# A change to a kernel

A Trainium2 kernel in raw Bass. Each change is traced through the code before it is run; then its result is given, and at the end why.

## The inputs

From the reference program:

~~~python
D_MODEL = 1024
BATCH = 1
SEQ = 512
DEPTH = 1
DEC_BATCH = 8
DEC_SEQ = 8
PAST_LEN = 2048
PAGE_SIZE = 128
SSM_WIDTH = D_MODEL // 2
SSM_GROUP = 16
SSM_GROUPS = SSM_WIDTH // SSM_GROUP
SSM_STATE = 64
DT_MIN = 0.001
DT_MAX = 0.1
SWA_HEADS = 8
SWA_KV_HEADS = 2
SWA_REP = SWA_HEADS // SWA_KV_HEADS
SWA_HEAD_DIM = 64
SWA_WIDTH = SWA_HEADS * SWA_HEAD_DIM
SWA_KV_WIDTH = SWA_KV_HEADS * SWA_HEAD_DIM
WINDOW = 128
REL_BUCKETS = 32
REL_MAX_DIST = 128
MEM_TOKENS = 256
MEM_HEADS = 4
MEM_HEAD_DIM = 128
MEM_WIDTH = MEM_HEADS * MEM_HEAD_DIM
N_BRANCHES = 3
IN_SPLITS = (SSM_WIDTH, SWA_WIDTH, SWA_KV_WIDTH, SWA_KV_WIDTH, MEM_WIDTH)
IN_COLS = sum(IN_SPLITS) + N_BRANCHES * D_MODEL
N_EXPERT_GROUPS = 4
EXPERTS_PER_GROUP = 8
N_EXPERTS = N_EXPERT_GROUPS * EXPERTS_PER_GROUP
TOP_K_IN_GROUP = 2
D_EXPERT = D_MODEL // 4
EPS = 1e-6
NEG_INF = -1e30
kernel_name = 'hybrid_s5_swa_sink_memx_hmoe_step'
~~~

The reference program's inputs, by name, type and shape:

~~~text
x_prompt: float32 [1, 512, 1024]
x_sample: float32 [8, 8, 1024]
cache_swa_k: float32 [1, 8, 128, 2, 64]
cache_swa_v: float32 [1, 8, 128, 2, 64]
state_ssm_re: float32 [1, 8, 32, 64]
state_ssm_im: float32 [1, 8, 32, 64]
cache_mem_k: float32 [1, 8, 256, 4, 128]
cache_mem_v: float32 [1, 8, 256, 4, 128]
mem_prompt: float32 [1, 256, 1024]
norm1_g: float32 [1, 1024]
w_in: float32 [1, 1024, 4864]
lam_re: float32 [1, 32, 64]
lam_im: float32 [1, 32, 64]
log_dt: float32 [1, 32]
bm_re: float32 [1, 32, 64, 16]
bm_im: float32 [1, 32, 64, 16]
cm_re: float32 [1, 32, 16, 64]
cm_im: float32 [1, 32, 16, 64]
d_skip: float32 [1, 512]
w_glu: float32 [1, 512, 512]
b_glu: float32 [1, 512]
sinks: float32 [1, 8]
rel_table: float32 [32, 8]
mem_norm_g: float32 [1, 1024]
w_mem_kv: float32 [1, 1024, 1024]
w_br_ssm: float32 [1, 512, 1024]
w_br_swa: float32 [1, 512, 1024]
w_br_mem: float32 [1, 512, 1024]
w_out: float32 [1, 1024, 1024]
norm2_g: float32 [1, 1024]
w_rg: float32 [1, 1024, 4]
b_rg: float32 [1, 4]
w_rexp: float32 [1, 1024, 32]
b_rexp: float32 [1, 32]
w_e_gate: float32 [1, 32, 1024, 256]
w_e_up: float32 [1, 32, 1024, 256]
w_e_down: float32 [1, 32, 256, 1024]
final_norm_g: float32 [1024]
~~~

## The kernel

This version passes the check below. Parts that the changes do not touch are left out, as marked.

~~~python
from contextlib import ExitStack
import concourse.bass as bass
from concourse import mybir
F32 = mybir.dt.float32
U32 = mybir.dt.uint32
I32 = mybir.dt.int32
ALU = mybir.AluOpType
ACT = mybir.ActivationFunctionType
AX = mybir.AxisListType.X
P = 128
D = 1024
KT = D // P
NP_, NB, NQ = 512, 8, 8
T = NP_ + NB * NQ
TT = 5
ROWS = [128, 128, 128, 128, 64]
TH = T // 2
G, CH, ST = 32, 16, 64
L = 8
NC = T // L
# ... lines 21 to 24 left out
NE, DE = 32, 256
PAIRS = 2 * T
RB = 64
OVER = 20
BLK = NE + OVER
NPAIR, NPAIR_ALL = NE // 2, BLK // 2
NOROW = 4096
# ... lines 32 to 34 left out
EPS = 1e-6
TWO_PI_A, TWO_PI_B, TWO_PI_C = 6.28125, 0.0019354820251464844, -1.7484555314695172e-07
MAGIC = 12582912.0
O_W = 0
O_X = 8192
O_TH = 12800
O_Z = 17408
O_O = 19712
O_H = O_Z
O_Q = 24320
# ... lines 45 to 49 left out
O_ONE = 31488
O_SM = 31616
O_PW = 32640
# ... lines 53 to 61 left out
A_VT, A_Y, A_UC, A_TAIL = O_A, O_A + 4096, O_A + 8704, O_A + 12800
A_US = A_TAIL
A_KS = A_TAIL + 2560
A_S = A_TAIL
# ... lines 66 to 77 left out
M_G2, M_GF, M_WR, M_BR = O_TH, O_TH + 1024, O_TH + 2048, O_TH + 2336
M_R = O_TH + 2372
M_XG, M_XGT = 22528, 24576
M_THE, M_HID, M_HT, M_YO = 26624, 27136, 27648, 28160
M_IDX = 30208
M_JUNK = O_PW
# ... lines 84 to 87 left out
def plan_chunks():
    chunks = []
    for first, end in ((0, NPAIR), (NPAIR, NPAIR_ALL)):
        for i in range(first, end + 1):
            chunks += [("gu", i, h, x) for h in range(2) for x in range(2)] if i < end else []
            chunks += [("d", i - 1, 0, x) for x in range(2)] if i > first else []
    return chunks
# ... lines 95 to 112 stand in the diff
    jobs += [f"q{m}" for m in range(4)] + [f"K{i}" for i in range(8)]
    jobs += [f"VT{i}" for i in range(4)] + [f"U{i}" for i in range(4)] + [f"B{i}" for i in range(4)]
    jobs += [f"g0{d}" for d in range(8)] + [f"qm{m}" for m in range(4)] + [f"Y{i}" for i in range(4)]
    jobs += [f"g{j}" for j in range(EARLY)]
# ... lines 117 to 119 left out
    jobs += ["S0"]
    for i in range(n + 1):
        jobs += [f"S{i + 1}"] if i + 1 < n else []
        jobs += [f"O{i - 1}"] if i >= 1 else []
# ... lines 124 to 131 stand in the diff
PIECES += [f"p{j}" for j in range(EARLY)]
for _j in range(EARLY, 16):
    PIECES += [f"p{_j}"] + ([f"g{_j + 3}a", f"g{_j + 3}b"] if _j + 3 < 16 else [])
# ... lines 135 to 145 left out
def build(nc, small, ssm, h0, xT, x, memT, wstream, wexp, bias, sbias, skT, sv, mkT, mv, cache_k, cache_v,
          const, rows, wr, out_y, out_kvp, out_mem, out_sk, out_sv, out_ssm):
    u_d = nc.dram_tensor("u_rows", [T, 512], F32)
    k_d = nc.dram_tensor("k_pad", [G, CH, 240], F32)
# ... lines 150 to 156 stand in the diff
            for i, (start, end) in enumerate(REGIONS):
                tensors.append(stack.enter_context(nc.sbuf_tensor(f"{name}{i}", [P, end - start], dtype)))
        return tensors
    sb = regions("sb", F32)
    with ExitStack() as ctx:
        def sem(name):
            return ctx.enter_context(nc.semaphore(name))
        ps = [ctx.enter_context(nc.psum_tensor(f"ps{i}", [P, 1024], F32)) for i in range(4)]
        def view(tensors, off, dims, p0=0, pn=P):
# ... lines 166 to 170 left out
        def at(off, *dims, p0=0, pn=P):
            return view(sb, off, dims, p0, pn)
        def pat(i, off, *dims, p0=0, pn=P):
            return bass.AP(ps[i], p0 * 1024 + off, [[1024, pn]] + [[s, n] for s, n in dims])
        ident = at(O_ID, (1, 128))
        ps_ready = sem("ps_ready")
        ps_free = [sem(f"ps_free{i}") for i in range(4)]
        vec_step, act_step, pool_step = sem("vec_step"), sem("act_step"), sem("pool_step")
# ... lines 179 to 185 stand in the diff
        exp_ssm, trig, ang_ready, par_ready = sem("exp_ssm"), sem("trig"), sem("ang_ready"), sem("par_ready")
        zero_set, y_built, vt_built = sem("zero_set"), sem("y_built"), sem("vt_built")
        ks_sb, vt_sb, ug_sb, b_sb = sem("ks_sb"), sem("vt_sb"), sem("ug_sb"), sem("b_sb")
        scan, scanned = sem("scan"), sem("scanned")
        yc_sb, gelu_in, gelu_th, zc_ready, z_sb = sem("yc_sb"), sem("gelu_in"), sem("gelu_th"), sem("zc_ready"), sem("z_sb")
        qm_sb, memn, memsq, mkv_sb, kmT_sb, thg_sb, zz_ready = (sem(n) for n in (
            "qm_sb", "memn", "memsq", "mkv_sb", "kmT_sb", "thg_sb", "zz_ready"))
        qz_ready, qzs_ready = sem("qz_ready"), sem("qzs_ready")
        stat_ready, exp_ready, p_ready, pt_ready, o_sb = (sem(n) for n in (
# ... lines 195 to 205 stand in the diff
        y_ld = [sem(f"y_ld{i}") for i in range(TT)]
        ew_ready = [sem(f"ew_ready{i}") for i in range(NSLOT)]
        ew_used = sem("ew_used")
        xg_ready = [sem(f"xg_ready{i}") for i in range(2)]
        y_sent = [sem(f"y_sent{i}") for i in range(2)]
        xt_ps, xT_sb, gu_ps, th_ready, hid_ready, hT_ps, hT_sb, y_ps, y_copied = (
            sem(n) for n in ("xt_ps", "xT_sb", "gu_ps", "th_ready", "hid_ready", "hT_ps", "hT_sb", "y_ps", "y_copied"))
        ssf, y_sum, y_done = sem("ssf"), sem("y_sum"), sem("y_done")
        out_st = sem("out_st")
        block = ctx.enter_context(nc.Block())
        def pair(job):
            return J[job] % 4
        def filled(eng, job):
            eng.wait_ge(ps_ready, J[job] + 1)
        def free_count(job):
            return J[job] // 4 + 1
        def wait_pos(eng, sem_, count):
            if count > 0:
                eng.wait_ge(sem_, count)
# ... lines 225 to 231 stand in the diff
                self.eng, self.step, self.count, self.last = eng, step, {}, None
            def do(self, ins, to=None, value=None):
                to = self.step if to is None else to
                ins.then_inc(to, 1)
                self.count[id(to)] = self.count.get(id(to), 0) + 1
                self.last = (to, self.count[id(to)] if value is None else value)
            def free(self, ins, job):
                self.do(ins, ps_free[pair(job)], free_count(job))
            def settle(self):
                self.eng.wait_ge(*self.last)
        @block.sync
        def _(sp):
            sp.wait_ge(ld["xT1"], 16)
            for s in range(RING):
                sp.dma_start(at(O_W + s * WB, (1, WB)), wstream[s]).then_inc(w_ready[s], 16)
            with sp.Fori(1, NBLOCKS // RING) as r:
                for s in range(RING):
                    sp.wait_ge(w_used, r * RING + (s + 1 - RING))
# ... lines 250 to 278 left out
        def _(pe):
            blocks_taken = [0]
            def take(job):
                if J[job] >= 4:
                    pe.wait_ge(ps_free[pair(job)], J[job] // 4)
            def weights():
                b = blocks_taken[0]
                blocks_taken[0] += 1
                pe.wait_ge(w_ready[b % RING], 16 * (b // RING + 1))
                return O_W + (b % RING) * WB
            owed = []
# ... lines 290 to 293 left out
            def mm(*a, **kw):
                return signed(nc.tensor.matmul(*a, **kw))
# ... lines 296 to 305 left out
            def rows_of(job, off, w, wn, n, src, t, kts=KT, wstep=None, srcw=T):
                wstep = wn if wstep is None else wstep
                R = ROWS[t]
                for kt in range(kts):
                    if job == "u0" and off == 0:
                        pe.wait_ge(xn_ready, kt + 1)
                    last = mm(pat(pair(job), off, (1, n), pn=R), at(src + kt * srcw + t * 128, (1, R)),
                              at(w + kt * wstep, (1, n)), start=(kt == 0), stop=(kt == kts - 1))
                return last
# ... lines 315 to 394 left out
            for i in range(4):
                take(f"Y{i}")
                for n in range(8):
                    g = 8 * i + n
                    dst = pat(pair(f"Y{i}"), n * 128, (1, 128), pn=NC)
# ... lines 400 to 498 left out
            def outputs(n):
# ... lines 500 to 515 left out
                elif kind == "ws":
                    pe.wait_ge(ld["svn"], 16)
                    pe.wait_ge(svn_ready, 16)
                    for kv in range(2):
                        for bb in range(NB):
                            dst = pat(p, kv * 256 + bb * 32, (1, 32), pn=64)
                            col = (kv * 2 + bb // 4) * 128 + (bb % 4) * 32
# ... lines 523 to 546 left out
            def piece(name):
# ... lines 548 to 557 left out
                else:
                    src = {"c": O_Z, "p": O_O + n // 8 * 2304}[kind]
# ... lines 560 to 583 left out
                    piece(q)
                if n < n_units:
                    turn(n)
# ... lines 587 to 598 stand in the diff
                take(f"x2T{t}")
                for kt in range(KT):
# ... lines 601 to 629 stand in the diff
                return SLOTS_E[n % NSLOT]
            def turn_rows(i):
                pe.wait_ge(xg_ready[i % 2], 16 * (i // 2 + 1))
# ... lines 633 to 681 left out
            def pairs(i0, i1):
                turn_rows(i0)
                for i in range(i0, i1):
                    body(i, first=(i == i0), last=(i == i1 - 1))
                turn_hidden(i1 - 1)
# ... lines 687 to 692 stand in the diff
            c = Chain(act, act_step)
            fn = nc.scalar.activation
            for i in range(2):
                act.dma_start(at(O_X + i * 4 * T, (1, 4 * T)), xT[:, i * 4 * T:(i + 1) * 4 * T]).then_inc(ld[f"xT{i}"], 16)
            act.dma_start(at(O_SM, (1, N_SMALL)), small).then_inc(ld["small"], 16)
            act.dma_start(at(O_TH, (1, 2048)), ssm).then_inc(ld["ssm"], 16)
            act.dma_start(at(O_ID, (1, 128)), const[:, 0:128]).then_inc(ld["const"], 16)
            act.wait_ge(ld["small"], 16)
            fn(at(O_SM + S_T, (1, 32)), at(O_SM + S_LD, (1, 32)), ACT.Exp).then_inc(exp_ssm, 1)
            for i in range(2):
                act.wait_ge(ld[f"xT{i}"], 16)
                fn(at(A_Y + i * 4 * T, (1, 4 * T)), at(O_X + i * 4 * T, (1, 4 * T)), ACT.Square).then_inc(x_sq, 1)
            act.wait_ge(ang_ready, 1)
            fn(at(O_SM + S_T + 32, (1, 32)), at(O_SM + S_T + 64, (1, 32)), ACT.Exp).then_inc(exp_ssm, 1)
            fn(at(O_SM + S_T + 96, (1, 64)), at(O_SM + S_T + 160, (1, 64)), ACT.Sin).then_inc(trig, 1)
            roots = [0]
            def root(ap):
                roots[0] += 1
                act.wait_ge(ms_ready, roots[0])
                fn(ap, ap, ACT.Sqrt).then_inc(root_ready, 1)
# ... lines 713 to 718 left out
            for t in range(TT):
                R = ROWS[t]
                copy_out(f"u{t}", at(A_US + t * 512, (1, 512), pn=R), pat(pair(f"u{t}"), 0, (1, 512), pn=R), u_sb)
            for t in range(TT):
                R = ROWS[t]
# ... lines 724 to 742 left out
            def early_gate(j):
                job = f"g{j}"
                filled(act, job)
                c.free(fn(at(O_UG + j * T, (TH, 2), (1, TH)), pat(pair(job), 0, (512, 2), (1, TH)), ACT.Tanh, scale=0.5), job)
            for i in range(4):
# ... lines 748 to 750 left out
                fn(at(A_GL + (i % 2) * 1024, (1, 1024), pn=NC), at(A_GL + (i % 2) * 1024, (1, 1024), pn=NC), ACT.Tanh,
                   scale=0.7978845608028654).then_inc(gelu_th, 1)
# ... lines 753 to 774 left out
            for m in range(4):
                filled(act, f"G{m}")
                c.free(fn(at(A_THG + m * T, (TH, 2), (1, TH)), pat(pair(f"G{m}"), 0, (512, 2), (1, TH)), ACT.Tanh, scale=0.5,
                          bias=at(O_SM + S_BG + m, (1, 1))), f"G{m}")
# ... lines 779 to 782 left out
            def exponentials(n):
# ... lines 784 to 788 left out
                if kind in ("w", "ws"):
                    keys = 136 if kind == "ws" else (256 if a else 128)
                    for m in range(4):
                        fn(at(sc + m * 256, (1, keys)), at(sc + m * 256, (1, keys)), ACT.Exp,
                           bias=at(stat(n, 1) + m, (1, 1)), accum_out=at(stat(n, 3) + m, (1, 1)))
                    fn(at(stat(n, 4), (1, 4)), at(stat(n, 2), (1, 4)), ACT.Exp).then_inc(exp_ready, 1)
                else:
                    for m in range(4 if kind == "m" else 1):
                        ins = fn(at(sc + m * 256, (1, 256)), pat(pair(f"S{n}"), m * 256, (1, 256)), ACT.Exp, scale=MEM_SCALE,
                                 bias=at(stat(n, 1) + m, (1, 1)), accum_out=at(stat(n, 3) + m, (1, 1)))
# ... lines 799 to 835 left out
            def gate_half(name):
# ... lines 837 to 841 left out
                if half:
                    act.wait_ge(*c.last)
                    act.sem_inc(gate_sb, 1)
# ... lines 845 to 856 left out
            def copy_x2T(t):
                R = ROWS[t]
                if t >= 2:
# ... lines 860 to 873 stand in the diff
            fn(at(R_ED, (1, 5)), at(R_ED, (1, 5)), ACT.Exp).then_inc(gate_e, 1)
            def rows_turned(i):
                act.wait_ge(xt_ps, i + 1)
                wait_pos(act, gu_ps, i - 1)
                fn(at(M_XGT + (i % 2) * 1024, (1, 1024)), pat(0, 0, (1, 1024)), ACT.Copy).then_inc(xT_sb, 1)
            def hidden_turned(i):
                act.wait_ge(hT_ps, i + 1)
                wait_pos(act, y_ps, i - 1)
                fn(at(M_HT + (i % 2) * 256, (1, 256)), pat(2, 0, (1, 256)), ACT.Copy).then_inc(hT_sb, 1)
# ... lines 883 to 899 left out
            def square(t):
                R = ROWS[t]
# ... lines 902 to 904 left out
                fn(at(M_JUNK, (1, D), pn=R), at(O_H + t * D, (1, D), pn=R), ACT.Square,
                   accum_out=at(R_SS + 8 + t, (1, 1), pn=R)).then_inc(ssf, 1)
# ... lines 907 to 912 left out
        def _(dve):
# ... lines 914 to 917 left out
            def op(ins, settle=True):
                c.do(ins)
                if settle:
                    c.settle()
            roots = [0]
            def inverse(ap):
                c.settle()
                dve.sem_inc(ms_ready, 1)
                roots[0] += 1
                dve.wait_ge(root_ready, roots[0])
                op(v.reciprocal(ap, ap))
# ... lines 929 to 947 left out
            for kt in range(KT):
                ins = v.scalar_tensor_tensor(at(O_X + kt * T, (1, T)), at(O_X + kt * T, (1, T)),
# ... lines 950 to 1008 left out
            for hf in range(2):
                dims = ((144, 16), (CH, 9), (1, CH))
                g0 = 16 * hf
                dst = at(A_Y + g0 * 144, *dims)
# ... lines 1013 to 1084 left out
            def advance(src, dst, k):
# ... lines 1086 to 1091 left out
                for comp, term in ((0, 3), (1, 2)):
                    part = at(A_S + comp * CS + dst, (1, G))
# ... lines 1094 to 1099 left out
            for n in range(NB):
                src, dst = (64 + n) * G, (73 + n) * G
# ... lines 1102 to 1129 left out
            for kt in range(KT):
                ins = v.scalar_tensor_tensor(at(A_MK + kt * MEM, (1, MEM)), at(A_MK + kt * MEM, (1, MEM)),
# ... lines 1132 to 1134 left out
            ins = v.scalar_tensor_tensor(at(O_Z, (1, 4 * T)), at(A_THG, (1, 4 * T)), 1.0, at(O_Z, (1, 4 * T)), ALU.add, ALU.mult)
# ... lines 1136 to 1139 left out
            def maxima(n):
# ... lines 1141 to 1145 left out
                if kind in ("w", "ws"):
# ... lines 1147 to 1154 left out
                    else:
# ... lines 1156 to 1158 left out
                        for kv in range(2):
                            ins = v.scalar_tensor_tensor(at(sc + kv * 512, (256, 2), (1, keys)),
# ... lines 1161 to 1220 left out
            for n in range(n_units + 2):
# ... lines 1222 to 1230 left out
                if n + 1 < n_units and UNITS[n + 1] == ("ms", 0, 0):
                    filled(dve, f"S{n + 1}")
                    place(1)
                for q in pieces_at(n):
                    if q[0] != "g":
# ... lines 1236 to 1324 stand in the diff
                op(v.tensor_scalar(at(dst, (1, n)), at(dst, (1, n)), MAGIC, None, ALU.subtract))
            whole(nb, cnt, 32, 1)
# ... lines 1327 to 1367 stand in the diff
                th, hid = at(M_THE + (i % 2) * 256, (1, 256)), at(M_HID + (i % 2) * 256, (1, 256))
                v.scalar_tensor_tensor(th, th, 1.0, g, ALU.add, ALU.mult).then_inc(t_ready, 1)
                dve.wait_ge(t_ready, i + 1)
# ... lines 1371 to 1376 left out
            def pairs(i0, i1):
                for i in range(i0, i1):
                    hidden(i)
                    if i > i0:
                        result(i - 1)
# ... lines 1382 to 1387 stand in the diff
                h = at(O_H + t * D, (1, D), pn=R)
                dve.wait_ge(y_ld[t], 32)
                op(v.scalar_tensor_tensor(h, at(A_WG + t * 2048, (1, D), pn=R), at(R_W0 + t, (1, 1), pn=R), h, ALU.mult, ALU.add))
                c.do(v.scalar_tensor_tensor(h, at(A_WG + t * 2048 + D, (1, D), pn=R), at(R_W1 + t, (1, 1), pn=R), h,
                                            ALU.mult, ALU.add), y_sum)
            def finish(t):
                R = ROWS[t]
                h = at(O_H + t * D, (1, D), pn=R)
                ss = at(R_SS + 8 + t, (1, 1), pn=R)
# ... lines 1397 to 1406 left out
        def _(pool):
# ... lines 1408 to 1414 left out
            for t in range(TT):
                R = ROWS[t]
# ... lines 1417 to 1471 left out
            for t in range(TT):
                R = ROWS[t]
                filled(pool, ("c7", "c7", "p7", "p7", "p15")[t])
                pool.dma_start(at(O_H + t * D, (1, D), pn=R), x[t * 128:t * 128 + R, :]).then_inc(ld["x"], 16)
            pool.wait_ge(gate_used, 16)
# ... lines 1477 to 1506 stand in the diff
            def gather(i):
                wait_pos(pool, xt_ps, i - 1)
                pool.indirect_dma_start(
                    out=at(M_XG + (i % 2) * 1024, (1, D)), out_offset=None, in_=x2_d[:, :],
                    in_offset=bass.IndirectOffsetOnAxis(at(M_IDX + 128 + i, (1, 1)).bitcast(U32), 0),
# ... lines 1512 to 1518 left out
            def pairs(i0, i1):
# ... lines 1520 to 1525 left out
                        scatter(i - 1)
                scatter(i1 - 1)
                for s in range(2):
# ... lines 1529 to 1534 stand in the diff
                for k in range(2):
                    pool.dma_start(at(A_WG + t * 2048 + k * D, (1, D), pn=R),
                                   y_d[k * T + t * 128:k * T + t * 128 + R, :]).then_inc(y_ld[t], 16)
            for t in range(TT):
                R = ROWS[t]
# ... lines 1540 to 1545 left out
def kernel(**inputs):
# ... lines 1547 to 1551 left out
    cat, tile = np.concatenate, np.tile
# ... lines 1553 to 1570 left out
    at = np.cumsum([0, 512, 512, 256, 512])
    ar = np.arange
# ... lines 1573 to 1596 left out
    table = cat([a["rel_table"], np.full((1, 8), -1e30, f32)])
# ... lines 1598 to 1600 left out
    bias = biases(ar(P), ar(256)).transpose(0, 2, 1).reshape(P, -1)
    sb_ = biases(ar(NQ), ar(136)).transpose(0, 2, 1).reshape(NQ, 2, 4, 136)
    sbias = tile(sb_.transpose(2, 0, 1, 3).reshape(32, -1), (4, 1))
    ck, cv = (a[m][0].reshape(NB, P, P) for m in ("cache_swa_k", "cache_swa_v"))
    skT = ck.transpose(2, 0, 1)
# ... lines 1606 to 1613 stand in the diff
    ins = dict(small=small, ssm=ssm, h0=h0, xT=xT, x=x, memT=memT, wstream=wstream, wexp=wexp, bias=bias, sbias=sbias,
               skT=skT, sv=sv, mkT=mkT, mv=mv, cache_k=ck, cache_v=cv, const=const.astype(f32), rows=rows, wr=wr)
    outs = dict(out_y=(T, D), out_kvp=(P, 256), out_mem=(MEM, 1024), out_sk=(NB, P, P), out_sv=(NB, P, P),
                out_ssm=(P, 9 * G))
# ... lines 1618 to 1634 left out
~~~

## The check

Each version is built for the chip and then run in the instruction-level simulator with its race detector on. The run must end, and the outputs must be finite and agree with the reference within bounds. A version can fail by a data race, a semaphore race, a deadlock, NaN or inf, wrong values, a read of memory that it has not written, or a refusal by the build. The simulator fills memory that was never written with NaN and refuses most reads of bytes that still belong to an earlier tile. The race detector takes semaphore waits and drains, with what follows from them, as order. Queue order serves between TensorE's matmuls and transposes, except in the row-tile case below; on another engine it does not order a compute instruction's write after an earlier compute instruction's read, whatever the distance. It also counts as data races, when nothing orders them, two engines on one PSUM bank and 32-partition quadrant, reads included; two matmuls from different row tiles of one tiling mode into one bank and quadrant; and two Pool instructions in which different Q7 cores both read or both write the same 16 partitions, the cores being counted from each operand's start partition. A wait on an engine's compute instruction covers its earlier compute instructions. Most reads of SBUF or PSUM bytes last written under another tensor's name are refused, padding included.

## Change 1, to the kernel above

~~~diff
--- before.py
+++ after.py
@@ -95,18 +95,21 @@
 CHUNKS = plan_chunks()
 CHUNK_AT = {name: n for n, name in enumerate(CHUNKS)}
 N_MAIN = 6 * NPAIR
-C_TRI, C_IOTA, C_PF, C_NOROW, N_CONST = 128, 256, 288, 298, 298 + NPAIR_ALL
+C_TRI, C_IOTA, C_PF, N_CONST = 128, 256, 320, 330
 _at = [M_R]
 def _take(n):
     _at[0] += n
     return _at[0] - n
-R_TRI, R_IOTA, R_PF, R_NOROW = _take(128), _take(32), _take(10), _take(NPAIR_ALL)
+R_TRI, R_IOTA, R_PF = _take(128), _take(64), _take(10)
 R_LG, R_GP, R_GM, R_IX = _take(36 * TT), _take(8 * TT), _take(8 * TT), _take(8 * TT)
 R_GX, R_GE, R_OG, R_EP, R_EM, R_ED = _take(TT), _take(4 * TT), _take(4 * TT), _take(8 * TT), _take(8 * TT), _take(TT)
-R_EK, R_MK, R_M, R_TM = _take(2 * TT), _take(64 * TT), _take(32 * TT), _take(32 * OVER)
-R_RK, R_NB, R_RA, R_OB, R_FL, R_OV = _take(192), _take(96), _take(10), _take(10), _take(10), _take(10)
-R_SL, R_PI, R_W0, R_W1, R_SS, R_HB = _take(10), _take(10), _take(TT), _take(TT), _take(16), _take(10)
-R_MC = R_RK
+R_EK, R_MK, R_M, R_MC = _take(2 * TT), _take(64 * TT), _take(32 * TT), _take(32 * TT)
+R_TM = O_PW + 1024
+R_NB, R_RA, R_OB, R_FL, R_OV = _take(96), _take(10), _take(10), _take(10), _take(10)
+R_W0, R_W1, R_SS, R_EPS = _take(TT), _take(TT), _take(16), _take(1)
+R_RH, R_EV, R_TB = _take(256), _take(128), _take(64)
+R_BV, R_CNT = R_LG, R_TM
+assert 10 * OVER <= 36 * TT + 8 * TT
 assert _at[0] <= O_Z
 def plan_jobs():
     jobs = ["ssq"] + [f"u{t}" for t in range(TT)] + [f"kv{t}" for t in range(TT)] + ["kT"]
@@ -124,8 +127,11 @@
         jobs += pieces_at(i)
         jobs += [f"T{i}"] if i < n else []
     jobs += pieces_at(n + 1)
-    jobs += [f"w{b}{t}" for b in range(4) for t in range(TT)]
-    jobs += ["x2T0"] + [j for t in range(TT) for j in ([f"x2T{t + 1}"] if t + 1 < TT else []) + [f"lg{t}"]] + ["rk"]
+    for t in range(TT):
+        jobs += [f"w0{t}"] + ([f"rk{t - 2}"] if t >= 2 else []) + [f"w1{t}"]
+        jobs += ([f"x2T{t - 1}"] if t >= 1 else []) + ([f"tb{t - 2}"] if t >= 2 else [])
+        jobs += [f"w2{t}"] + ([f"lg{t - 1}"] if t >= 1 else []) + [f"w3{t}"]
+    jobs += [f"rk{TT - 2}", f"x2T{TT - 1}", f"tb{TT - 2}", f"lg{TT - 1}", f"rk{TT - 1}", f"tb{TT - 1}", "cnt"]
     return {j: i for i, j in enumerate(jobs)}
 EARLY = 4
 PIECES = [f"c{d}" for d in range(8)] + [f"g{j}{h}" for j in range(EARLY, EARLY + 3) for h in "ab"]
@@ -150,7 +156,6 @@
     kvs_d = nc.dram_tensor("kv_sample", [64, 256], F32)
     x2_d = nc.dram_tensor("xn2_rows", [T, D], F32)
     y_d = nc.dram_tensor("expert_rows", [PAIRS, D], F32)
-    tab_d = nc.dram_tensor("pair_table", [P * NPAIR_ALL, 1], U32)
     def regions(name, dtype):
         tensors = []
         with ExitStack() as stack:
@@ -179,7 +184,7 @@
         w_ready = [sem(f"w_ready{i}") for i in range(RING)]
         w_used = sem("w_used")
         ld = {n: sem("ld_" + n) for n in ("small", "ssm", "xT0", "xT1", "const", "h0", "memT", "bias", "samp", "svn", "uc", "T",
-                                          "x", "rows", "wr", "tab", "tb")}
+                                          "x", "rows", "wr")}
         x_sq, ones_set, xn_ready = sem("x_sq"), sem("ones_set"), sem("xn_ready")
         u_sb, kv_sb, kT_sb, q_sb = sem("u_sb"), sem("kv_sb"), sem("kT_sb"), sem("q_sb")
         u_out, kvs_out, kz_out = sem("u_out"), sem("kvs_out"), sem("kz_out")
@@ -195,11 +200,10 @@
             "stat_ready", "exp_ready", "p_ready", "pt_ready", "o_sb"))
         ldmk, ldmv = [sem("ldmk0"), sem("ldmk1")], [sem("ldmv0"), sem("ldmv1")]
         gate_sb, gate_used, h_ready = sem("gate_sb"), sem("gate_used"), sem("h_ready")
-        ss2, x2_ready, x2T_sb, lg_sb, gate_d, gate_e, m_onehot, rk_sb, slot_ready, tab_set, idx_ready = (
-            sem(n) for n in ("ss2", "x2_ready", "x2T_sb", "lg_sb", "gate_d", "gate_e", "m_onehot", "rk_sb",
-                             "slot_ready", "tab_set", "idx_ready"))
+        ss2, rt_ready, x2_ready, x2T_sb, gate_d, gate_e, m_onehot, oh_ready, idx_ready = (
+            sem(n) for n in ("ss2", "rt_ready", "x2_ready", "x2T_sb", "gate_d", "gate_e", "m_onehot", "oh_ready", "idx_ready"))
+        oh2_ready, tb2_ps, eps_set = sem("oh2_ready"), sem("tb2_ps"), sem("eps_set")
         xg_clear = sem("xg_clear")
-        scat = sem("scat")
         mk_used, mv_used, t_ready, svn_ready, up_sb, ms_ready, root_ready = sem("mk_used"), sem("mv_used"), sem("t_ready"), sem("svn_ready"), sem("up_sb"), sem("ms_ready"), sem("root_ready")
         k_out = [sem(f"k_out{i}") for i in range(4)]
         x2_out = [sem(f"x2_out{i}") for i in range(2)]
@@ -225,7 +229,7 @@
         def gate_slot(j):
             return O_UG + j * T if j < EARLY else O_PW + (j % 3) * T
         def overflow(eng):
-            eng.wait_ge(idx_ready, 1)
+            eng.wait_ge(idx_ready, 2)
             return eng.value_load(at(M_IDX + 256 + OVER, (1, 1), pn=1).bitcast(I32), min_val=0, max_val=OVER)
         class Chain:
             def __init__(self, eng, step):
@@ -587,12 +591,6 @@
             for q in pieces_at(n_units + 1):
                 piece(q)
             pe.wait_ge(gate_used, 16)
-            for b in range(4):
-                w = weights()
-                for t in range(TT):
-                    take(f"w{b}{t}")
-                    rows_of(f"w{b}{t}", 0, w, 256, 256, O_Q, t).then_inc(ps_ready, 1)
-                owed.append((w_used, 1))
             def turn_norm(t):
                 R = ROWS[t]
                 pe.wait_ge(x2_ready, t + 1)
@@ -601,29 +599,61 @@
                     last = turn_tile(pat(pair(f"x2T{t}"), kt * 128, (1, R)),
                                      at(M_X2 + (t % 2) * 1024 + kt * 128, (1, 128), pn=R), at(O_ID, (1, R), pn=R))
                 last.then_inc(ps_ready, 1)
-            pe.wait_ge(ld["wr"], 16)
-            turn_norm(0)
-            for t in range(TT):
-                R = ROWS[t]
-                if t + 1 < TT:
-                    turn_norm(t + 1)
+            def logits(t):
+                R = ROWS[t]
                 pe.wait_ge(x2T_sb, t + 1)
                 take(f"lg{t}")
                 for kt in range(KT):
                     last = mm(pat(pair(f"lg{t}"), 0, (1, 36), pn=R), at(M_X2T + (t % 2) * 1024 + kt * 128, (1, R)),
                               at(M_WR + kt * 36, (1, 36)), start=(kt == 0), stop=(kt == KT - 1))
                 last.then_inc(ps_ready, 1)
-            pe.wait_ge(m_onehot, 1)
-            take("rk")
-            p = pair("rk")
-            for t in range(TT + 1):
-                R = ROWS[t] if t < TT else 128
-                dst = pat(p, t * 32, (1, 32), pn=R)
+            def ranks(t):
+                R = ROWS[t]
+                pe.wait_ge(m_onehot, t + 1)
+                take(f"rk{t}")
+                dst = pat(pair(f"rk{t}"), 0, (1, 32), pn=R)
+                last = mm(dst, at(R_TRI, (1, R), pn=R), at(R_M + t * 32, (1, 32), pn=R), start=True, stop=(t == 0))
                 if t:
-                    last = mm(dst, at(O_ONE, (1, R)), at(R_MC + (t - 1) * 32, (1, 32)), start=True, stop=(t == TT))
-                if t < TT:
-                    last = mm(dst, at(R_TRI, (1, R), pn=R), at(R_M + t * 32, (1, 32), pn=R), start=(t == 0), stop=True)
-            last.then_inc(ps_ready, 1)
+                    last = mm(dst, at(O_ONE, (1, R)), at(R_MC + (t - 1) * 32, (1, 32)), start=False, stop=True)
+                last.then_inc(ps_ready, 1)
+            def table(t):
+                R = ROWS[t]
+                pe.wait_ge(oh_ready, t + 1)
+                take(f"tb{t}")
+                for x in range(2):
+                    for k in range(2):
+                        last = mm(pat(pair(f"tb{t}"), 0, (1, NPAIR), p0=RB * x, pn=RB),
+                                  at(R_RH + (t % 2) * 128 + k * RB, (1, RB), pn=R),
+                                  at(R_EV + (t % 2) * 64 + k * 32 + x, (2, NPAIR), pn=R), start=(k == 0), stop=(k == 1))
+                last.then_inc(ps_ready, 1)
+            pe.wait_ge(ld["wr"], 16)
+            w_out = [None] * 4
+            for t in range(TT):
+                for b in range(4):
+                    if t == 0:
+                        w_out[b] = weights()
+                    take(f"w{b}{t}")
+                    rows_of(f"w{b}{t}", 0, w_out[b], 256, 256, O_Q, t).then_inc(ps_ready, 1)
+                    if t == TT - 1:
+                        owed.append((w_used, 1))
+                    if b == 0 and t >= 2:
+                        ranks(t - 2)
+                    if b == 1 and t >= 1:
+                        turn_norm(t - 1)
+                    if b == 1 and t >= 2:
+                        table(t - 2)
+                    if b == 2 and t >= 1:
+                        logits(t - 1)
+            ranks(TT - 2)
+            turn_norm(TT - 1)
+            table(TT - 2)
+            logits(TT - 1)
+            ranks(TT - 1)
+            table(TT - 1)
+            pe.wait_ge(m_onehot, TT + 1)
+            take("cnt")
+            mm(pat(pair("cnt"), 0, (1, 32)), at(O_ONE, (1, 128)), at(R_MC + (TT - 1) * 32, (1, 32)),
+               start=True, stop=True).then_inc(ps_ready, 1)
             def weights_of(name):
                 n = CHUNK_AT[name]
                 pe.wait_ge(ew_ready[n % NSLOT], 16 * (n // NSLOT + 1))
@@ -687,6 +717,13 @@
                 down(i1 - 1)
             pairs(0, NPAIR)
             with pe.If(overflow(pe) > 0):
+                pe.wait_ge(oh2_ready, 1)
+                for x in range(2):
+                    for n in range(10):
+                        R = ROWS[n % TT]
+                        last = mm(pat(2, 512, (1, OVER // 2), p0=RB * x, pn=RB), at(R_TM + n * RB, (1, RB), pn=R),
+                                  at(R_BV + n * OVER + x, (2, OVER // 2), pn=R), start=(n == 0), stop=(n == 9))
+                last.then_inc(tb2_ps, 1)
                 pairs(NPAIR, NPAIR_ALL)
         @block.scalar
         def _(act):
@@ -860,14 +897,16 @@
                     filled(act, f"lg{t - 2}")
                 copy_out(f"x2T{t}", at(M_X2T + (t % 2) * 1024, (128, KT), (1, R)),
                          pat(pair(f"x2T{t}"), 0, (128, KT), (1, R)), x2T_sb)
+            act.wait_ge(eps_set, 1)
             for t in range(TT):
                 R = ROWS[t]
-                act.wait_ge(h_ready, 15 + t + 1)
-                fn(at(M_JUNK, (1, D), pn=R), at(O_H + t * D, (1, D), pn=R), ACT.Square,
-                   accum_out=at(R_SS + t, (1, 1), pn=R)).then_inc(ss2, 1)
-                root(at(R_SS + t, (1, 1), pn=R))
                 if t >= 1:
                     copy_x2T(t - 1)
+                act.wait_ge(h_ready, 4 * (t + 1))
+                ss = at(R_SS + t, (1, 1), pn=R)
+                fn(at(M_JUNK, (1, D), pn=R), at(O_H + t * D, (1, D), pn=R), ACT.Square, accum_out=ss).then_inc(ss2, 1)
+                act.wait_ge(ss2, t + 1)
+                fn(ss, ss, ACT.Sqrt, scale=1.0 / D, bias=at(R_EPS, (1, 1), pn=R)).then_inc(rt_ready, 1)
             copy_x2T(TT - 1)
             act.wait_ge(gate_d, 1)
             fn(at(R_GE, (1, 20)), at(R_GE, (1, 20)), ACT.Exp).then_inc(gate_e, 1)
@@ -1236,89 +1275,111 @@
                         piece(q)
             c.settle()
             dve.wait_ge(ld["x"], 16 * TT)
-            for b in range(4):
-                for t in range(TT):
-                    R, job = ROWS[t], f"w{b}{t}"
-                    filled(dve, job)
-                    h = at(O_H + t * D + b * 256, (1, 256), pn=R)
-                    c.free(v.scalar_tensor_tensor(h, pat(pair(job), 0, (1, 256), pn=R), 0.5, h, ALU.mult, ALU.add), job)
-                    c.settle()
-                    dve.sem_inc(h_ready, 1)
             dve.wait_ge(ld["rows"], 32)
             op(v.memset(at(R_LG, (1, 36 * TT)), 0.0), False)
             op(v.memset(at(R_GP, (1, 8 * TT)), -3.0e38), False)
-            def logits(t):
-                R = ROWS[t]
-                filled(dve, f"lg{t}")
-                c.free(v.tensor_tensor(at(R_LG + 36 * t, (1, 36), pn=R), pat(pair(f"lg{t}"), 0, (1, 36), pn=R),
-                                       at(M_BR, (1, 36), pn=R), ALU.add), f"lg{t}")
+            c.do(v.memset(at(R_EPS, (1, 1)), EPS), eps_set)
             dve.wait_ge(ld["wr"], 16)
-            for t in range(TT):
+            n5 = TT
+            def add_h(b, t):
+                R, job = ROWS[t], f"w{b}{t}"
+                filled(dve, job)
+                h = at(O_H + t * D + b * 256, (1, 256), pn=R)
+                c.free(v.scalar_tensor_tensor(h, pat(pair(job), 0, (1, 256), pn=R), 0.5, h, ALU.mult, ALU.add), job)
+                c.settle()
+                dve.sem_inc(h_ready, 1)
+            def norm(t):
                 R = ROWS[t]
                 ss = at(R_SS + t, (1, 1), pn=R)
-                dve.wait_ge(ss2, t + 1)
-                op(v.tensor_scalar(ss, ss, 1.0 / D, EPS, ALU.mult, ALU.add))
-                inverse(ss)
+                dve.wait_ge(rt_ready, t + 1)
+                op(v.reciprocal(ss, ss))
                 if t >= 2:
                     dve.wait_ge(x2_out[t % 2], 16 * (t // 2))
                     filled(dve, f"x2T{t - 2}")
                 c.do(v.scalar_tensor_tensor(at(M_X2 + (t % 2) * 1024, (1, D), pn=R), at(O_H + t * D, (1, D), pn=R), ss,
                                             at(M_G2, (1, D), pn=R), ALU.mult, ALU.mult), x2_ready)
+            def choose(t):
+                R, lg, gp, gm, ix = ROWS[t], R_LG + 36 * t, R_GP + 8 * t, R_GM + 8 * t, R_IX + 8 * t
+                ep, em, gx, mk = R_EP + 8 * t, R_EM + 8 * t, R_GX + t, R_MK + 32 * t
+                filled(dve, f"lg{t}")
+                c.free(v.tensor_tensor(at(lg, (1, 36), pn=R), pat(pair(f"lg{t}"), 0, (1, 36), pn=R), at(M_BR, (1, 36), pn=R),
+                                       ALU.add), f"lg{t}")
+                c.settle()
+                op(v.tensor_copy(at(gp, (1, 4)), at(lg, (1, 4))))
+                op(v.max(at(gm, (1, 8)), at(gp, (1, 8))))
+                op(v.max_index(at(ix, (1, 8)).bitcast(U32), at(gm, (1, 8)), at(gp, (1, 8))))
+                op(v.tensor_copy(at(gx, (1, 1)), at(ix, (1, 1)).bitcast(U32)))
+                op(v.tensor_tensor(at(R_OG + 4 * t, (1, 4)), at(R_IOTA, (1, 4)), at(gx, (0, 4)), ALU.is_equal))
+                op(v.tensor_tensor(at(R_TM, (8, 4), (1, 8)), at(lg + 4, (8, 4), (1, 8)), at(R_OG + 4 * t, (1, 4), (0, 8)), ALU.mult))
+                op(v.tensor_reduce(at(ep, (1, 8)), at(R_TM, (1, 8), (8, 4)), AX, ALU.add))
+                op(v.max(at(em, (1, 8)), at(ep, (1, 8))))
+                op(v.max_index(at(ix, (1, 8)).bitcast(U32), at(em, (1, 8)), at(ep, (1, 8))))
+                ek = at(R_EK + t, (n5, 2))
+                op(v.tensor_copy(ek, at(ix, (1, 2)).bitcast(U32)))
+                op(v.scalar_tensor_tensor(ek, at(gx, (0, 2)), 8.0, ek, ALU.mult, ALU.add))
+                op(v.tensor_tensor(at(mk, (32 * n5, 2), (1, 32)), at(R_IOTA, (0, 2), (1, 32)), at(R_EK + t, (n5, 2), (0, 32)),
+                                   ALU.is_equal))
+                if R < P:
+                    op(v.memset(at(R_M + 32 * t, (1, 32)), 0.0))
+                c.do(v.tensor_tensor(at(R_M + 32 * t, (1, 32), pn=R), at(mk, (1, 32), pn=R), at(mk + 32 * n5, (1, 32), pn=R),
+                                     ALU.add), m_onehot)
+                c.settle()
+                c.do(v.tensor_tensor(at(R_EV + (t % 2) * 64, (32, 2), (1, 32)), at(mk, (32 * n5, 2), (1, 32)),
+                                     at(R_PF + t, (n5, 2), (0, 32)), ALU.mult))
+                mc = at(R_MC + 32 * t, (1, 32))
+                if t:
+                    ins = v.tensor_tensor(mc, at(R_MC + 32 * (t - 1), (1, 32)), at(R_M + 32 * t, (1, 32)), ALU.add)
+                else:
+                    ins = v.tensor_copy(mc, at(R_M, (1, 32)))
+                c.do(ins, m_onehot if t == TT - 1 else None)
+            def place_rows(t):
+                R, mk = ROWS[t], R_MK + 32 * t
+                filled(dve, f"rk{t}")
+                c.free(v.tensor_tensor(at(R_TM, (32, 2), (1, 32), pn=R), at(mk, (32 * n5, 2), (1, 32), pn=R),
+                                       pat(pair(f"rk{t}"), 0, (0, 2), (1, 32), pn=R), ALU.mult), f"rk{t}")
+                c.settle()
+                op(v.tensor_reduce(at(R_RA + t, (n5, 2), pn=R), at(R_TM, (32, 2), (1, 32), pn=R), AX, ALU.add))
+                c.do(v.tensor_tensor(at(R_RH + (t % 2) * 128, (RB, 2), (1, RB), pn=R), at(R_IOTA, (0, 2), (1, RB), pn=R),
+                                     at(R_RA + t, (n5, 2), (0, RB), pn=R), ALU.is_equal), oh_ready)
+            def add_table(t):
+                filled(dve, f"tb{t}")
+                tb, part = at(R_TB, (1, NPAIR)), pat(pair(f"tb{t}"), 0, (1, NPAIR))
+                c.free(v.tensor_tensor(tb, tb, part, ALU.add) if t else v.tensor_copy(tb, part), f"tb{t}")
+                c.settle()
+            def numbers(src, col, n):
+                f, z = at(src, (1, n)), at(R_TB + 32, (1, n))
+                op(v.tensor_scalar(z, f, 0.0, float(NOROW + 1), ALU.is_equal, ALU.mult))
+                op(v.scalar_tensor_tensor(f, z, -1.0, f, ALU.add, ALU.add))
+                op(v.tensor_scalar(z, f, float(T), -float(T), ALU.is_ge, ALU.mult), False)
+                op(v.tensor_copy(at(M_IDX + col, (1, n)).bitcast(U32), f))
+                op(v.tensor_tensor(z, z, f, ALU.add))
+                c.do(v.tensor_copy(at(M_IDX + 128 + col, (1, n)).bitcast(U32), z), idx_ready)
+            for t in range(TT):
+                add_h(0, t)
                 if t >= 2:
-                    logits(t - 2)
-            logits(TT - 2)
-            logits(TT - 1)
-            c.settle()
-            n5 = TT
-            op(v.tensor_copy(at(R_GP, (8, n5), (1, 4)), at(R_LG, (36, n5), (1, 4))))
-            for t in range(n5):
-                op(v.max(at(R_GM + 8 * t, (1, 8)), at(R_GP + 8 * t, (1, 8))), False)
-            c.settle()
-            for t in range(n5):
-                op(v.max_index(at(R_IX + 8 * t, (1, 8)).bitcast(U32), at(R_GM + 8 * t, (1, 8)), at(R_GP + 8 * t, (1, 8))), False)
-            c.settle()
-            op(v.tensor_copy(at(R_GX, (1, n5)), at(R_IX, (8, n5)).bitcast(U32)), False)
-            op(v.tensor_tensor(at(R_GE, (4, n5), (1, 4)), at(R_LG, (36, n5), (1, 4)), at(R_GM, (8, n5), (0, 4)), ALU.subtract))
-            op(v.tensor_tensor(at(R_OG, (4, n5), (1, 4)), at(R_IOTA, (0, n5), (1, 4)), at(R_GX, (1, n5), (0, 4)), ALU.is_equal))
-            op(v.tensor_tensor(at(R_TM, (32, n5), (8, 4), (1, 8)), at(R_LG + 4, (36, n5), (8, 4), (1, 8)),
-                               at(R_OG, (4, n5), (1, 4), (0, 8)), ALU.mult))
-            op(v.tensor_reduce(at(R_EP, (8, n5), (1, 8)), at(R_TM, (32, n5), (1, 8), (8, 4)), AX, ALU.add))
-            for t in range(n5):
-                op(v.max(at(R_EM + 8 * t, (1, 8)), at(R_EP + 8 * t, (1, 8))), False)
-            c.settle()
-            for t in range(n5):
-                op(v.max_index(at(R_IX + 8 * t, (1, 8)).bitcast(U32), at(R_EM + 8 * t, (1, 8)), at(R_EP + 8 * t, (1, 8))), False)
+                    place_rows(t - 2)
+                add_h(1, t)
+                if t >= 2:
+                    add_table(t - 2)
+                add_h(2, t)
+                if t >= 1:
+                    choose(t - 1)
+                add_h(3, t)
+                if t == TT - 1:
+                    place_rows(t - 1)
+                norm(t)
+            add_table(TT - 2)
+            choose(TT - 1)
+            place_rows(TT - 1)
+            add_table(TT - 1)
+            numbers(R_TB, 0, NPAIR)
+            op(v.tensor_tensor(at(R_GE, (4, n5), (1, 4)), at(R_LG, (36, n5), (1, 4)), at(R_GM, (8, n5), (0, 4)), ALU.subtract), False)
             c.do(v.tensor_tensor(at(R_ED, (1, n5)), at(R_EM + 1, (8, n5)), at(R_EM, (8, n5)), ALU.subtract), gate_d)
             c.settle()
-            op(v.tensor_copy(at(R_EK, (n5, 2), (1, n5)), at(R_IX, (1, 2), (8, n5)).bitcast(U32)))
-            op(v.scalar_tensor_tensor(at(R_EK, (n5, 2), (1, n5)), at(R_GX, (0, 2), (1, n5)), 8.0, at(R_EK, (n5, 2), (1, n5)),
-                                      ALU.mult, ALU.add))
-            op(v.tensor_tensor(at(R_MK, (32, 2 * n5), (1, 32)), at(R_IOTA, (0, 2 * n5), (1, 32)),
-                               at(R_EK, (1, 2 * n5), (0, 32)), ALU.is_equal))
-            op(v.tensor_tensor(at(R_M, (1, 32 * n5)), at(R_MK, (1, 32 * n5)), at(R_MK + 32 * n5, (1, 32 * n5)), ALU.add))
-            op(v.memset(at(R_M + 32 * 4, (1, 32), p0=64, pn=64), 0.0))
-            op(v.tensor_copy(at(R_MC, (1, 32)), at(R_M, (1, 32))))
-            for t in range(1, n5):
-                ins = v.tensor_tensor(at(R_MC + 32 * t, (1, 32)), at(R_MC + 32 * (t - 1), (1, 32)), at(R_M + 32 * t, (1, 32)), ALU.add)
-                c.do(ins, m_onehot if t == n5 - 1 else None)
-                c.settle()
-            dve.wait_ge(gate_e, 2)
-            op(v.tensor_reduce(at(R_W0, (1, n5)), at(R_GE, (4, n5), (1, 4)), AX, ALU.add), False)
-            op(v.tensor_scalar(at(R_W1, (1, n5)), at(R_ED, (1, n5)), 1.0, None, ALU.add))
-            op(v.tensor_tensor(at(R_W0, (1, n5)), at(R_W0, (1, n5)), at(R_W1, (1, n5)), ALU.mult))
-            op(v.reciprocal(at(R_W0, (1, n5)), at(R_W0, (1, n5))))
-            op(v.tensor_scalar(at(R_W0, (1, n5)), at(R_W0, (1, n5)), 0.5, None, ALU.mult))
-            op(v.tensor_tensor(at(R_W1, (1, n5)), at(R_W0, (1, n5)), at(R_ED, (1, n5)), ALU.mult), False)
-            filled(dve, "rk")
-            for t in range(TT + 1):
-                R = ROWS[t] if t < TT else 128
-                ins = v.tensor_copy(at(R_RK + 32 * t, (1, 32), pn=R), pat(pair("rk"), 32 * t, (1, 32), pn=R))
-                if t < TT:
-                    c.do(ins)
-                else:
-                    c.free(ins, "rk")
-            op(v.memset(at(R_RK + 32 * 4, (1, 32), p0=64, pn=64), 0.0))
-            cnt, nb, inc, ovo = R_RK + 160, R_NB, R_NB + 32, R_NB + 64
+            cnt, nb, inc, ovo = R_CNT, R_NB, R_NB + 32, R_NB + 64
+            filled(dve, "cnt")
+            c.free(v.tensor_copy(at(cnt, (1, 32)), pat(pair("cnt"), 0, (1, 32))), "cnt")
+            c.settle()
             def whole(dst, src, n, less):
                 op(v.tensor_scalar(at(dst, (1, n)), at(src, (1, n)), 1.0 / RB, -(less + RB / 2 - 0.5) / RB, ALU.mult, ALU.add))
                 op(v.tensor_scalar(at(dst, (1, n)), at(dst, (1, n)), MAGIC, None, ALU.add))
@@ -1327,41 +1388,18 @@
             op(v.tensor_scalar(at(nb, (1, 32)), at(nb, (1, 32)), 0.0, None, ALU.max))
             op(v.tensor_tensor_scan(at(inc, (1, 32)), at(O_ONE, (1, 32)), at(nb, (1, 32)), 0.0, ALU.mult, ALU.add))
             op(v.tensor_tensor(at(ovo, (1, 32)), at(inc, (1, 32)), at(nb, (1, 32)), ALU.subtract))
-            op(v.tensor_tensor(at(R_TM, (160, 2), (1, 160)), at(R_MK, (160, 2), (1, 160)), at(R_RK, (0, 2), (1, 160)), ALU.mult))
-            op(v.tensor_reduce(at(R_RA, (1, 10)), at(R_TM, (32, 10), (1, 32)), AX, ALU.add))
-            op(v.tensor_tensor(at(R_TM, (32, 10), (1, 32)), at(R_MK, (32, 10), (1, 32)), at(ovo, (0, 10), (1, 32)), ALU.mult))
-            op(v.tensor_reduce(at(R_OB, (1, 10)), at(R_TM, (32, 10), (1, 32)), AX, ALU.add), False)
-            ra, ob, fl, ov, ek = (at(o, (1, 10)) for o in (R_RA, R_OB, R_FL, R_OV, R_EK))
-            whole(R_FL, R_RA, 10, 0)
-            op(v.tensor_scalar(ov, fl, 1.0, None, ALU.is_ge), False)
-            op(v.tensor_tensor(ob, ob, fl, ALU.add))
-            op(v.tensor_scalar(ob, ob, float(NE - 1), None, ALU.add))
-            op(v.tensor_tensor(ob, ob, ek, ALU.subtract))
-            op(v.tensor_tensor(ob, ob, ov, ALU.mult))
-            op(v.tensor_tensor(ob, ob, ek, ALU.add))
-            op(v.scalar_tensor_tensor(ra, fl, -float(RB), ra, ALU.mult, ALU.add))
-            hb = at(R_HB, (1, 10))
-            op(v.tensor_scalar(hb, ob, 0.5, -0.25, ALU.mult, ALU.add))
-            op(v.tensor_scalar(hb, hb, MAGIC, None, ALU.add))
-            op(v.tensor_scalar(hb, hb, MAGIC, None, ALU.subtract))
-            op(v.scalar_tensor_tensor(ra, ob, float(RB), ra, ALU.mult, ALU.add))
-            op(v.scalar_tensor_tensor(ra, hb, -float(P), ra, ALU.mult, ALU.add))
-            op(v.scalar_tensor_tensor(ra, ra, float(NPAIR_ALL), hb, ALU.mult, ALU.add))
-            op(v.tensor_copy(at(R_SL, (1, 10)).bitcast(U32), ra), False)
-            c.do(v.tensor_copy(at(R_PI, (1, 10)).bitcast(U32), at(R_PF, (1, 10))), slot_ready)
             op(v.tensor_tensor(at(R_TM, (32, OVER), (1, 32)), at(inc, (0, OVER), (1, 32)), at(R_IOTA, (1, OVER), (0, 32)), ALU.is_le))
             op(v.tensor_reduce(at(R_TM, (1, OVER)), at(R_TM, (32, OVER), (1, 32)), AX, ALU.add))
             op(v.tensor_scalar(at(R_TM, (1, OVER)), at(R_TM, (1, OVER)), float(NE - 1), None, ALU.min))
             op(v.tensor_copy(at(M_IDX + 256, (1, OVER)).bitcast(I32), at(R_TM, (1, OVER))), False)
             c.do(v.tensor_copy(at(M_IDX + 256 + OVER, (1, 1)).bitcast(I32), at(inc + 31, (1, 1))), idx_ready)
-            dve.wait_ge(ld["tb"], 16)
-            tb, tf, tg = M_IDX, M_IDX + 64, M_IDX + 128
-            def ids(o):
-                return at(o, (1, NPAIR_ALL))
-            op(v.tensor_copy(ids(tf), ids(tb).bitcast(U32)))
-            op(v.tensor_scalar(ids(tg), ids(tf), float(T), -float(T), ALU.is_ge, ALU.mult))
-            op(v.tensor_tensor(ids(tf), ids(tf), ids(tg), ALU.add))
-            c.do(v.tensor_copy(ids(tg).bitcast(U32), ids(tf)), idx_ready)
+            dve.wait_ge(gate_e, 2)
+            op(v.tensor_reduce(at(R_W0, (1, n5)), at(R_GE, (4, n5), (1, 4)), AX, ALU.add), False)
+            op(v.tensor_scalar(at(R_W1, (1, n5)), at(R_ED, (1, n5)), 1.0, None, ALU.add))
+            op(v.tensor_tensor(at(R_W0, (1, n5)), at(R_W0, (1, n5)), at(R_W1, (1, n5)), ALU.mult))
+            op(v.reciprocal(at(R_W0, (1, n5)), at(R_W0, (1, n5))))
+            op(v.tensor_scalar(at(R_W0, (1, n5)), at(R_W0, (1, n5)), 0.5, None, ALU.mult))
+            op(v.tensor_tensor(at(R_W1, (1, n5)), at(R_W0, (1, n5)), at(R_ED, (1, n5)), ALU.mult))
             def hidden(i):
                 dve.wait_ge(th_ready, i + 1)
                 g, u = pat(1, (i % 2) * 512, (1, 256)), pat(1, (i % 2) * 512 + 256, (1, 256))
@@ -1382,6 +1420,22 @@
                 result(i1 - 1)
             pairs(0, NPAIR)
             with dve.If(overflow(dve) > 0):
+                ra, ob, fl, ov = (at(o, (1, 10)) for o in (R_RA, R_OB, R_FL, R_OV))
+                op(v.tensor_tensor(at(R_TM, (32, 10), (1, 32)), at(R_MK, (32, 10), (1, 32)), at(ovo, (0, 10), (1, 32)), ALU.mult))
+                op(v.tensor_reduce(ob, at(R_TM, (32, 10), (1, 32)), AX, ALU.add), False)
+                whole(R_FL, R_RA, 10, 0)
+                op(v.tensor_scalar(ov, fl, 1.0, None, ALU.is_ge), False)
+                op(v.scalar_tensor_tensor(ob, fl, -1.0, ob, ALU.add, ALU.add), False)
+                op(v.scalar_tensor_tensor(ra, fl, -float(RB), ra, ALU.mult, ALU.add))
+                op(v.tensor_tensor(ov, ov, at(R_PF, (1, 10)), ALU.mult), False)
+                bv = at(R_BV, (OVER, 10), (1, OVER))
+                op(v.tensor_tensor(bv, at(R_IOTA, (0, 10), (1, OVER)), at(R_OB, (1, 10), (0, OVER)), ALU.is_equal))
+                op(v.tensor_tensor(bv, bv, at(R_OV, (1, 10), (0, OVER)), ALU.mult))
+                c.do(v.tensor_tensor(at(R_TM, (RB, 10), (1, RB)), at(R_IOTA, (0, 10), (1, RB)), at(R_RA, (1, 10), (0, RB)),
+                                     ALU.is_equal), oh2_ready)
+                dve.wait_ge(tb2_ps, 1)
+                op(v.tensor_copy(at(R_TB, (1, OVER // 2)), pat(2, 512, (1, OVER // 2))))
+                numbers(R_TB, NPAIR, OVER // 2)
                 pairs(NPAIR, NPAIR_ALL)
             def combine(t):
                 R = ROWS[t]
@@ -1477,30 +1531,14 @@
             pool.dma_start(at(M_G2, (1, 2048)), bass.AP(rows.tensor, rows.offset, [[0, P], [1, 2048]])).then_inc(ld["rows"], 16)
             pool.dma_start(at(M_WR, (1, 324)), wr).then_inc(ld["wr"], 16)
             pool.dma_start(at(R_TRI, (1, N_CONST - 128)), const[:, 128:N_CONST]).then_inc(ld["rows"], 16)
-            pool.wait_ge(ld["rows"], 32)
-            c = Chain(pool, pool_step)
-            c.do(nc.gpsimd.tensor_copy(at(M_IDX, (1, NPAIR_ALL)).bitcast(U32), at(R_NOROW, (1, NPAIR_ALL))))
-            c.settle()
-            pool.dma_start(tab_d[:, :].rearrange("(p b) o -> p (b o)", b=NPAIR_ALL), at(M_IDX, (1, NPAIR_ALL)).bitcast(U32))\
-                .then_inc(tab_set, 16)
-            filled(pool, f"w3{TT - 1}")
-            nc.gpsimd.memset(at(M_XG, (1, 2048)), 0.0).then_inc(xg_clear, 1)
             for t in range(TT):
                 R = ROWS[t]
+                if t == TT - 1:
+                    filled(pool, f"w3{t}")
+                    nc.gpsimd.memset(at(M_XG, (1, 2048)), 0.0).then_inc(xg_clear, 1)
                 pool.wait_ge(x2_ready, t + 1)
                 pool.dma_start(x2_d[t * 128:t * 128 + R, :], at(M_X2 + (t % 2) * 1024, (1, D), pn=R)).then_inc(x2_out[t % 2], 16)
-            pool.wait_ge(slot_ready, 1)
-            pool.wait_ge(tab_set, 16)
-            for k in range(2):
-                for t in range(TT):
-                    R = ROWS[t]
-                    pool.indirect_dma_start(
-                        out=tab_d[:, :], out_offset=bass.IndirectOffsetOnAxis(at(R_SL + k * TT + t, (1, 1), pn=R).bitcast(U32), 0),
-                        in_=at(R_PI + k * TT + t, (1, 1), pn=R).bitcast(U32), in_offset=None).then_inc(scat, 16)
-            pool.wait_ge(scat, 160)
-            pool.dma_start(at(M_IDX, (1, NPAIR_ALL)).bitcast(U32), tab_d[:, :].rearrange("(p b) o -> p (b o)", b=NPAIR_ALL))\
-                .then_inc(ld["tb"], 16)
-            pool.wait_ge(idx_ready, 2)
+            pool.wait_ge(idx_ready, 1)
             pool.wait_ge(x2_out[0], 48)
             pool.wait_ge(x2_out[1], 32)
             pool.wait_ge(xg_clear, 1)
@@ -1529,6 +1567,7 @@
                     pool.wait_ge(y_sent[s], 16 * (i1 // 2))
             pairs(0, NPAIR)
             with pool.If(overflow(pool) > 0):
+                pool.wait_ge(idx_ready, 3)
                 pairs(NPAIR, NPAIR_ALL)
             for t in range(TT):
                 R = ROWS[t]
@@ -1606,8 +1645,8 @@
     sv = cv.transpose(1, 0, 2).reshape(P, -1)
     mkT = a["cache_mem_k"][0].transpose(0, 3, 2, 1).reshape(NB, P, -1)
     mv = a["cache_mem_v"][0].reshape(NB, 2, P, 512).transpose(0, 2, 1, 3).reshape(NB, P, -1)
-    pid = cat([k * T + t * 128 + ar(P)[:, None] for k in range(2) for t in range(TT)], axis=1)
-    const = cat([np.eye(P), np.triu(np.ones((P, P)), 1), tile(ar(32), (P, 1)), pid, np.full((P, NPAIR_ALL), NOROW)], axis=1)
+    pid = 1 + cat([k * T + t * 128 + ar(P)[:, None] for k in range(2) for t in range(TT)], axis=1)
+    const = cat([np.eye(P), np.triu(np.ones((P, P)), 1), tile(ar(64), (P, 1)), pid], axis=1)
     rows = cat([a["norm2_g"][0], a["final_norm_g"]])[None]
     wr = cat([a["w_rg"][0], a["w_rexp"][0]], axis=1)
     wr = cat([columns_block(wr, ar(36)), tile(cat([a["b_rg"][0], a["b_rexp"][0]]), (P, 1))], axis=1)
~~~

### Trace

1. Hunks in order.
   - Constants: iota becomes 64 wide, C_NOROW goes, R_TM moves to O_PW+1024, and R_RH, R_EV, R_TB, R_EPS are new. R_BV aliases R_LG; R_CNT aliases R_TM.
   - Jobs: w, rk, x2T, tb, lg are interleaved, and "cnt" comes last.
   - DRAM and semaphores: tab_d, scat, slot_ready and the tab/tb loads go. rt_ready, oh_ready, oh2_ready, tb2_ps and eps_set come.
   - overflow(): waits for idx_ready 2.
   - PE: four weight blocks are held across t; rank, table and count matmuls are added; an overflow table goes to ps2 column 512.
   - ACT: Sqrt with scale and bias replaces the exchange with DVE.
   - DVE: per-tile routing, numbers(), and overflow arithmetic inside the If.
   - Pool: table scatter and reload go, and gathers start at idx_ready 1. Host: pid gains 1.

2. Space. M_R = 12800+2372 = 15172. Takes: 202 + 300 + 130 + 650 + 136 + 27 + 448 = 1893, ending at 17065, below O_Z = 17408. The const DMA writes 330-128 = 202 words, exactly TRI, IOTA and PF. R_BV needs 200 of 220. R_TM is 33664 to 34304. M_JUNK ends at 33664, and the third gate slot ends at 32640+1728 = 34368. No overlap with junk.

3. Do the engines meet the jobs in one order? The list for t=4 is w04, rk2, w14, x2T3, tb2, w24, lg3, w34, then rk3, x2T4, tb3, lg4, rk4, tb4, cnt. PE issues the same. DVE goes add_h, place_rows(2), add_h, add_table(2), add_h, choose(3), add_h, place_rows(3), norm(4), add_table(3), choose(4), place_rows(4), add_table(4), numbers, cnt. ACT supplies x2T. Every DVE wait is for a job already issuable: place_rows(3) needs rk3, which needs m_onehot 4 from choose(3). norm(4) needs rt_ready 5, behind h_ready 20 and copy_x2T(3). No cycle.

4. Can PE hold four weight blocks? `O_W` to `O_X` is 8192 words and a block is 8 k-tiles by 256 = 2048, so the ring has four. Each `weights()` call at t=0 comes after earlier matmuls that can carry the owed release. The final blocks are released at t=4. Closed by the ring size.

5. Norm on ACT. Square, `act.wait_ge(ss2, t + 1)`, then Sqrt(ss/D + EPS). R_EPS is written by a memset with eps_set, waited before the loop. DVE waits rt_ready t+1, then takes the reciprocal. Both sides drop the same five root exchanges, so later root counts agree.

6. Ranks. For t=1, start=True on the TRI product, then start=False with O_ONE and R_MC[0]. MC[0] comes before the M write that makes m_onehot 2, and that wait covers earlier DVE instructions. At t=4 m_onehot goes 5, then 6 for MC[4]; cnt waits 6. M rows 64 to 127 are memset first.

7. Table double buffers. EV[t%2] is rewritten by choose(t) after add_table(t-1), hence after table(t-2) was filled. place_rows(t) also follows add_table(t-1). The x=1 output starts at partition 64, so its start flag clears only quadrants 2 and 3, as the Trainium skill's PSUM page puts it. All lhsT start at row 0, so no different row tiles meet.

8. Values. A slot receives pid+1 or zero. Empty: z = 4097, f = 4096; then 4096-576 = 3520, outside 576 rows, as before. Pair 700: value 701, f = 700, token 124. Expert 2i+x lands in half x, column i. Ranks of 64 or more match no iota and stay out.

9. numbers() settles between dependent steps; the unsettled z write is covered by the next settled copy. idx_ready goes 1, 2 (overflow list and count), then 3 inside the If; pool waits 3 before the extra gathers.

10. Overflow. ob = ovo + fl - 1, ra = rank - 64·fl, ov = (fl≥1)·(pid+1). Column 5·k+4 of R_RA has only 64 rows written by place_rows, so the 128-row arithmetic reads older bytes there. Who wrote them is not printed. PE reads only `pn=R` = 64 rows of those columns, so they reach no result. ps2 column 512 is ordered by oh2_ready and tb2_ps; the printed expert-phase copy uses pat(2, 0..255).

11. M_X2 and M_X2T are now written while PE still reads O_Q (24320 to 28928). Does either overlap O_Q? Their definitions are among the left-out lines. M_XG, which does overlap, keeps its wait: `filled(pool, f"w3{t}")` at t=4 before the memset.

12. What did idx_ready cover before, and what now? It used to follow the last PSUM read of routing. Now idx_ready 1 comes before DVE's copy of "cnt". Pool gathers, xg_ready rises, and PE writes ps0 for turned rows and, after xT_sb, ps1 for gate/up. ACT's gate_d wait also precedes the cnt copy. Nothing printed orders that copy before those writes. If pair("cnt") is 0 or 1, the printed lines alone do not show that access ordered; if it is 2 or 3, PE writes there only after hid_ready, which DVE raises after the copy.

13. Which pair is it? From "w00" to "cnt" is exactly 40 jobs, so the pair equals that of w00. The count before it depends on left-out lines 117 to 119 and the unit list. The printed part gives 56 jobs up to the early gates, and the remainder cannot be formed. The point stays open, with roughly even weight before allowing that every other hazard was handled.

14. Neighbours. Removed pool waits slot_ready, tab_set and scat, and DVE's removed wait for tb, served only the removed table. R_GE reads R_LG before the If overwrites it as R_BV, with settles between.

15. Weighing. Order, values and buffers close. The riskiest access is the cnt read against the first expert matmuls; `hid_ready` closes it if cnt sits in pair 2 or 3. The printed lines establish no certain fault, so a pass is forecast, with a PSUM data race as the main alternative.

Verdict before the run: it passes the check (chance of passing: 60 in 100).

### Result

The version deadlocked.

~~~text
DeadlockException: Deadlock detected!
simulate(): machine quiescent with 11 timeline(s) still parked — deadlock:
  Core 0: DVE waits for an instruction of its own.
  The program has branches, so an instruction said to be still to come may never run.
  Core 0: DVE is stuck at I-6920 (TensorScalarPtr, kernel.py:1445): vec_step (Sem105) is 323 and must be >= 340. DVE I-6922 (TensorScalarPtr, kernel.py:1444) would add 1, but comes 1 instruction after this wait, on the same engine; 13 more instructions would add to it.
  Core 0: SP is stuck at I-7370 (EventSemaphore, just after kernel.py:261): barrier_Pool_Activation_PE_DVE_SP_release (Sem97) is 0 and must be >= 1. PL I-7373 (EventSemaphore) would add 4, but comes 8 instructions after I-7346, where PL is stuck.
  Core 0: PL is stuck at I-7346 (DMACopy, kernel.py:1464): y_done (Sem239) is 0 and must be >= 1. DVE I-6933 (TensorScalarPtr, kernel.py:1454) would add 1, but comes 6 instructions after I-6920, where DVE is stuck; 
~~~

## Trying a fix

DVE waits at I-6920 for vec_step 340 and holds 323; the message is cut after PL's entry, and PL and SP only follow. `Chain.do` counts while the code is built, whichever way a branch goes. Change 1 put counted work inside `dve.If(overflow(dve) > 0)`: up to `bv` there are 11 vec_step increments (`whole` gives three), the copy to R_TB is one and `numbers` gives five. The sum is 17, exactly 340 - 323. With no overflow they never run, yet the settle in `combine(0)` counts them. A repair must keep branch increments out of vec_step's count on both paths. A separate semaphore for the branch does this without a matching total in an Else. oh2_ready and idx_ready 3 are waited only inside branches. No other printed branch body adds to a Chain count.

~~~diff
--- before.py
+++ after.py
@@ -204,4 +204,5 @@
             sem(n) for n in ("ss2", "rt_ready", "x2_ready", "x2T_sb", "gate_d", "gate_e", "m_onehot", "oh_ready", "idx_ready"))
         oh2_ready, tb2_ps, eps_set = sem("oh2_ready"), sem("tb2_ps"), sem("eps_set")
+        ov_step = sem("ov_step")
         xg_clear = sem("xg_clear")
         mk_used, mv_used, t_ready, svn_ready, up_sb, ms_ready, root_ready = sem("mk_used"), sem("mv_used"), sem("t_ready"), sem("svn_ready"), sem("up_sb"), sem("ms_ready"), sem("root_ready")
@@ -1421,4 +1422,5 @@
             pairs(0, NPAIR)
             with dve.If(overflow(dve) > 0):
+                c.step = ov_step
                 ra, ob, fl, ov = (at(o, (1, 10)) for o in (R_RA, R_OB, R_FL, R_OV))
                 op(v.tensor_tensor(at(R_TM, (32, 10), (1, 32)), at(R_MK, (32, 10), (1, 32)), at(ovo, (0, 10), (1, 32)), ALU.mult))
@@ -1437,4 +1439,5 @@
                 op(v.tensor_copy(at(R_TB, (1, OVER // 2)), pat(2, 512, (1, OVER // 2))))
                 numbers(R_TB, NPAIR, OVER // 2)
+                c.step = vec_step
                 pairs(NPAIR, NPAIR_ALL)
             def combine(t):
~~~

Inside the branch every settle counts ov_step from zero; outside, vec_step has the same count on both paths, so `combine(0)` waits for 323, which is reached. `combine` issues an `op` before it settles, so the branch's last entry is replaced. One semaphore is added where the change removed two net, so the limit on semaphores is not at risk. What remains is the tail from the settle in `combine(0)` on, which has not run, and any fault in the final values. Chance of passing: 86 in 100.

The patched version passed the check.

The run confirms that the deadlock is gone; the patched version was not run on a chip. The patch is a cure: the branch settles on `ov_step`, later waits count only unconditional `vec_step` increments, and it gives up no overlap and no part of the change. The deadlock message, with `vec_step` exactly the branch's 17 increments short, shows that the overflow branch was skipped in that run, so its path with `ov_step` is not proven. The sentence before the patch that a repair "must keep branch increments out of vec_step's count" is too strict: an Else that adds the same total would also make the later waits reachable.

## Why change 1 failed

A wait placed after a runtime branch may ask only for a count that every path reaches. `Chain.do` keeps its total in Python and `settle` bakes that total into a wait. Before the change no chained routing operation printed here stood inside the DVE branch, so both paths left the same count. A chip would hang too whenever the branch is skipped; the debugging page of the Trainium skill lists unsatisfiable semaphore waits as a cause of hangs.

The trace in hindsight. No step compared the two paths at the instructions after the branch. Step 10 followed the arithmetic inside the If, and step 9 followed `idx_ready` to 3 there. Step 3 closed the deadlock question on the order of the jobs and the semaphores between engines; its "Every DVE wait is for a job already issuable" looked at waits for jobs and left out DVE's waits on its own count.

Tracing the zero-overflow path into `combine`, where `op(v.scalar_tensor_tensor(h, ...` settles, would have shown a target that could not be reached. Step 15's "The printed lines establish no certain fault" was therefore wrong: the fault is certain whenever the overflow count is zero. Its "Order, values and buffers close" was false as to order for the same reason.

The suspicion of steps 12 and 13, the copy of "cnt" against the first expert matmuls, concerns lines that the patched version leaves unchanged. Its run reported no race there. The job difference of 40 recounts correctly.

To carry over. When semaphore-counted operations move inside a runtime branch and their expected totals are kept in Python, trace the path that skips the branch and compare the first later wait with the increments that really ran.
